# A change to a kernel

A Trainium2 kernel in raw Bass. Each change is traced through the code before it is run; then its result is given, and at the end why.

## The inputs

From the reference program:

~~~python
D_MODEL = 1024
BATCH = 1
SEQ = 512
DEPTH = 1
GRID_W = 64
CTX_LEN = 256
N_BRANCH = 4
MIX_WIDTH = D_MODEL // N_BRANCH
POOL_WINDOWS = (2, 4, 8, 16)
POOL_GROUPS = len(POOL_WINDOWS)
FNET_GROUPS = 4
HYENA_ORDER = 2
HYENA_BANDS = 16
HYENA_POS_DIM = 1 + 2 * HYENA_BANDS
HYENA_FILTER_HIDDEN = 64
HYENA_DECAY_TARGET = 1e-2
HYENA_FAST_DECAY = 0.3
HYENA_SLOW_DECAY = 1.5
HYENA_DECAY_SHIFT = 0.05
SHORT_CONV = 3
NA_HEAD_DIM = 64
NA_HEADS = MIX_WIDTH // NA_HEAD_DIM
NA_WIN_H = 8
NA_WIN_W = 16
FFN_HIDDEN = 2816
EPS = 1e-6
NEG_INF = -1e30
POOL_OFF = 0
FNET_OFF = POOL_OFF + MIX_WIDTH
HYENA_OFF = FNET_OFF + MIX_WIDTH
NA_OFF = HYENA_OFF + 3 * MIX_WIDTH
GATE_OFF = NA_OFF + 3 * MIX_WIDTH
IN_WIDTH = GATE_OFF + N_BRANCH * D_MODEL
N_MIXERS = 2
N_META = 16
FOX_HEADS = 16
FOX_HEAD_DIM = D_MODEL // FOX_HEADS
FOX_Q_BLOCK = 128
HGRN_EXPAND = 128
HGRN_HEADS = D_MODEL // HGRN_EXPAND
HGRN_DK = HGRN_EXPAND
HGRN_DV = D_MODEL // HGRN_HEADS
HGRN_CHUNK = 64
def setup_inputs(seed=0):
    out = dict(first_inputs(seed))
    for name, value in second_inputs(seed + 1).items():
        if name != "x":
            out[name + "_2"] = value
    return out
def setup_inputs(seed=0):
    import zlib
    import numpy as np
    out = dict(_drawn_inputs(seed))
    spreads = {}
    factors = {'ctx': 3.453,
     'b_mod': 4.329,
     'norm1_g': 8.0,
     'norm2_g': 7.646,
     'pool_scale': 8.0,
     'hyena_conv_b': 8.0,
     'hyena_filt_w1': 5.405,
     'hyena_filt_b1': 8.0,
     'hyena_filt_w2': 5.805,
     'hyena_filt_b2': 8.0,
     'hyena_filt_w3': 5.415,
     'hyena_filt_b3': 8.0,
     'hyena_freq': 8.0,
     'na_rpb': 8.0,
     'ffn_conv_b': 8.0,
     'attn_norm_2': 8.0,
     'ffn_norm_2': 3.906,
     'final_norm_2': 2.888,
     'fox_q_norm_2': 8.0,
     'fox_k_norm_2': 8.0}
    for name, (base, spread) in spreads.items():
        noise = np.random.default_rng([zlib.crc32(name.encode()), seed]).standard_normal(out[name].shape)
        drawn = base * np.exp(spread * noise) if base else spread * noise
        out[name] = jnp.asarray(drawn.astype(out[name].dtype))
    for name, factor in factors.items():
        out[name] = (out[name] * factor).astype(out[name].dtype)
    return out
~~~

## The kernel

This version passes the check below. Parts that the changes do not touch are left out, as marked.

~~~python
import math
import numpy as np
import concourse.bass as bass
from concourse import mybir
from concourse.alu_op_type import AluOpType as ALU
F32 = mybir.dt.float32
F32R = mybir.dt.float32r
ACT = mybir.ActivationFunctionType
AX = mybir.AxisListType
L = 512
NT = 528
ROW = 576
# ... lines 13 to 28 left out
class Tally:
# ... lines 30 to 36 left out
    def name(self, *key):
        self.value[key] = self.n
    def at(self, *key):
        return self.sem, self.value.get(key, 1) if self.counting else self.value[key]
    def last(self):
# ... lines 42 to 49 left out
class InOrder:
# ... lines 51 to 55 left out
    def act(self, o, i, f, key=(), bias=None, scale=1.0, accum=None):
        kw = {} if bias is None else {"bias": bias}
        if accum is not None:
            kw["accum_out"] = accum
        self.after_own()
        self.e.activation(o, i, f, scale=scale, **kw).then_inc(*self.done.to(*key))
    def tt(self, o, a, b, op, key=()):
        self.after_own()
        self.e.tensor_tensor(o, a, b, op).then_inc(*self.done.to(*key))
# ... lines 65 to 70 left out
    def stt(self, o, a, s, b, op0, op1, key=()):
        self.after_own()
        self.e.scalar_tensor_tensor(o, a, s, b, op0, op1).then_inc(*self.done.to(*key))
    def cp(self, o, a, key=()):
        self.after_own()
        self.e.tensor_copy(o, a).then_inc(*self.done.to(*key))
    def rcp(self, o, a, key=()):
        self.after_own()
        self.e.reciprocal(o, a).then_inc(*self.done.to(*key))
    def memset(self, o, v, key=()):
        self.after_own()
        self.e.memset(o, v).then_inc(*self.done.to(*key))
    def add_min(self, o, a, b, least, key=()):
        self.after_own()
        self.e.tensor_tensor_reduce(o, a, b, -1.0, 3.0e38, ALU.add, ALU.min, least).then_inc(*self.done.to(*key))
    def negmax(self, o, a, key=()):
        self.after_own()
        self.e.tensor_reduce(o, a, AX.X, ALU.max, negate=True).then_inc(*self.done.to(*key))
    def scan(self, o, a, b, key=()):
        self.after_own()
        self.e.tensor_tensor_scan(o, a, b, 0.0, ALU.mult, ALU.add).then_inc(*self.done.to(*key))
def build(nc, A, out):
# ... lines 93 to 96 left out
    PS = nc.alloc_psum_tensor("PS", [128, 4096], F32)
    def bank(b, n=512, p0=0, p1=128, off=0):
        return PS[p0:p1, b * 512 + off:b * 512 + off + n]
    pe, dve, acts, pool = (Tally(nc.alloc_semaphore(n)) for n in ("pe_done", "dve_done", "act_done", "pool_done"))
# ... lines 101 to 105 left out
    SM = sbt("SM", [128, 144], F32, 2880)
    CACT = sbt("CACT", [128, 16], F32, 3456)
    RST = sbt("RST", [128, 528], F32, 3520)
    FIX = 5632
    assert NV * 4 <= 960
    WS = sbt("WS", [128, 3, 2048], F32, FIX)
    WH = sbt("WH", [128, 2, 2048], F32R, FIX + 24 * U8)
    WL = sbt("WL", [128, 2, 2048], F32R, FIX + 40 * U8)
    WO = (FIX + 24 * U8, FIX + 40 * U8)
    XO = FIX + 56 * U8
    XHR = sbt("XH", [128, 8, ROW], F32R, XO)
    XLR = sbt("XL", [128, 8, ROW], F32R, XO + 32 * ROW)
    SQR = sbt("SQ", [128, 8, ROW], F32, XO + 32 * ROW)
    XH, XL, SQ = (t[:, :, ROW - NT:ROW] for t in (XHR, XLR, SQR))
    XHT, XLT, SQT = (t[:, :, ROW - L:ROW] for t in (XHR, XLR, SQR))
    ZO = XO + 64 * ROW
    HH = sbt("HH", [128, 22, L], F32R, ZO)
    HL = sbt("HL", [128, 22, L], F32R, ZO + 45056)
    X = sbt("X", [128, 8, L], F32, ZO + 90112)
    TO = ZO + 90112 + 16384
    T = [sbt(f"T{i}", [128, L], F32, TO + 2048 * i) for i in range(3)]
    assert base + TO + 6144 <= nc.sbuf_usable_end
    def zone(name, shape, dt, k):
        return sbt(name, shape, dt, ZO + int(k * U8))
# ... lines 130 to 157 left out
    HV = zone("HV", [128, 6, L], F32, 52)
# ... lines 159 to 189 left out
    NTP = [zone(f"NTP{i}", [128, 768], F32, 52 + 3 * i) for i in range(4)]
    AT = sbt("AT", [128, 4, 8], F32, 2880 + 256)
    NPT = [[zone(f"NPT0{j}", [128, 6, 2, 128], F32R, 24 + 6 * j) for j in range(2)],
# ... lines 193 to 196 left out
    MGH = zone("MGH", [128, 8, L], F32R, 16)
    MGL = zone("MGL", [128, 8, L], F32R, 32)
# ... lines 199 to 232 left out
    DECAYS = nc.dram_tensor("decays", (16, NT), F32, kind="Internal").ap()
# ... lines 234 to 236 left out
    VP = [room(f"VP{i}", [128, 5, 128], F32, 20.625 + 2.5 * i) for i in range(2)]
    SUMS = [room(f"SUMS{i}", [128, L], F32, 25.625 + 2 * i) for i in range(2)]
    E4 = zone("E4", [128, 2, 128], F32, 71.5)
# ... lines 240 to 245 stand in the diff
    SHIFTED = SM[:, 136:138]
    CA = CACT[:, :].rearrange("p (j k) -> p j k", j=2)
    MT = MODT[:, :].rearrange("p (m j) -> p m j", j=2)
    def vec(name, i=0, p0=0, p1=128):
        c = VOFF[name] + i
        return VT[p0:p1, c:c + 1]
# ... lines 252 to 257 left out
    w_in, w_mod, w_br, w_out = (rows(n) for n in ("w_in", "w_mod", "w_branch", "w_out"))
    w_up, w_dn, f_in, f_out = (rows(n) for n in ("ffn_w_up", "ffn_w_down", "fox_w_in", "fox_w_out"))
    u_in, u_out = (rows(n) for n in ("ffn_w_in", "ffn_w_out"))
    def cols(w, c, n, raw=False, k0=0, k1=8):
# ... lines 262 to 267 stand in the diff
    GATE = len(chunks)
    for dd in range(4):
        chunks += [cols(w_in, 2048 + b * 1024 + dd * 256, 256) for b in range(4)]
        chunks.append(cols(w_br, dd * 256, 256))
    OUT1 = len(chunks)
    chunks += [cols(w_out, 256 * i, 256) for i in range(4)]
    UP1 = len(chunks)
    chunks += [pairs(w_up, f) for f in range(22)]
    DN1 = len(chunks)
    chunks += [cols(w_dn, 128 * m, 128, k0=11 * h, k1=11 * h + 11) for m in range(8) for h in range(2)]
    FOXP = len(chunks)
    chunks += [cols(f_in, 256 * i, 256) for i in range(12)] + [cols(f_in, 4096, 16)]
    chunks += [cols(f_in, 256 * i, 256) for i in range(12, 16)]
# ... lines 281 to 287 stand in the diff
    RAW = 8
    ws_in = [nc.alloc_semaphore(f"ws_in{i}") for i in range(3)]
    def slot(j):
        return (j - (j > GATE)) % 3
    arrived, filled = [], [0, 0, 0]
    for j, c in enumerate(chunks):
        if j >= RAW:
# ... lines 295 to 301 stand in the diff
    def weights(j):
        nk, n = chunks[j][1:3]
        return tuple(w[:, place(j), 0:nk * n].rearrange("p (k n) -> p k n", k=nk) for w in (WH, WL))
    freed = {j: ("w", j - 2) for j in range(RAW + 2, NCH)}
    freed[PROJ] = ("w", 1)
    freed[PROJ + 1] = ("w", 3)
# ... lines 308 to 313 stand in the diff
            e.wait_ge(*dve.at("wl", GATE))
        if j in (GATE + 2, GATE + 3):
            e.wait_ge(*dve.at("na_max", 8 * (j - GATE) - 9))
        if j == UP1 + 3:
            e.wait_ge(*pe.at("shifted"))
        if j == OUT2 + 2:
            e.wait_ge(*pe.at("fx_scores", 13, 2))
        if j < RAW + 3:
# ... lines 322 to 327 stand in the diff
    def hi_chunk(a, j):
        if j >= NCH:
            return
        nk, n = chunks[j][1:3]
        a.e.wait_ge(ws_in[slot(j)], arrived[j])
        if j in freed:
            a.e.wait_ge(*pe.at(*freed[j]))
        a.act(WH[:, place(j), 0:nk * n], stage(j), ACT.Copy, key=("wh", j))
    def lo_chunk(v, j):
        if j >= NCH:
            return
        nk, n = chunks[j][1:3]
        w = WH[:, place(j), 0:nk * n].bitcast(F32)
        if j == OUT2 + 1:
            v.e.wait_ge(*pe.at("fx_scores", 15, 2))
        v.e.wait_ge(*acts.at("wh", j))
        v.tt(WL[:, place(j), 0:nk * n], stage(j), w, ALU.subtract, key=("wl", j))
    def hi_half(a, j, h):
        if h == 0:
            a.e.wait_ge(ws_in[slot(j)], arrived[j])
            a.e.wait_ge(*pe.at("gate_half", 2 * (j - GATE) - 1))
# ... lines 349 to 352 left out
    def lo_half(v, j, h):
        s = slice(1024 * h, 1024 * h + 1024)
        v.e.wait_ge(*acts.at("wh", j, h))
# ... lines 356 to 358 left out
    def mod_in_load(e, i):
        e.dma_start(MODW[i][:, :, :], w_mod[:, :, 256 * i:256 * i + 256]).then_inc(landing(f"mod_in{i}"), 16)
    LOADS = {}
    def landing(name):
        if name not in LOADS:
            LOADS[name] = nc.alloc_semaphore(f"ld_{name}")
        return LOADS[name]
    def landed(name, n=1):
        return landing(name), 16 * n
    def terms(w, wl, c, n=128, tok=(0, L), XX=(XHT, XLT), nk=8, k0=0):
        return [(w[:, k, c:c + n], wl[:, k, c:c + n], XX[0][:, k0 + k, tok[0]:tok[1]],
                 XX[1][:, k0 + k, tok[0]:tok[1]]) for k in range(nk)]
    def terms_t(w, wl, tok, XX=(XH, XL)):
        return [(XX[0][:, k, tok[0]:tok[1]], XX[1][:, k, tok[0]:tok[1]], w[:, k, :], wl[:, k, :]) for k in range(8)]
    def prod(e, o, trms, key=None, first=True, last=True):
        n = len(trms)
        for i, (lh, ll, rh, rl) in enumerate(trms):
            e.matmul(o, lh, rh, start=first and i == 0, stop=False)
            e.matmul(o, lh, rl, start=False, stop=False)
            ins = e.matmul(o, ll, rh, start=False, stop=last and i == n - 1)
        if key:
            ins.then_inc(*pe.to(*key))
# ... lines 381 to 385 left out
    def prod_by_rows(e, outs, trms, ready, key, between={}):
        for k in range(8):
            if k in between:
                between[k]()
            e.wait_ge(*ready(k))
            for o, tm in zip(outs, trms):
                lh, ll, rh, rl = tm[k]
                e.matmul(o, lh, rh, start=k == 0, stop=False)
                e.matmul(o, lh, rl, start=False, stop=False)
                ins = e.matmul(o, ll, rh, start=False, stop=k == 7)
        ins.then_inc(*pe.to(*key))
    def sums_pe(e, name, tile, n, start, stop, key, step=512):
        for i, x in enumerate(range(0, n, 128)):
            w = min(128, n - x)
            ins = e.matmul(bank(3, 1, p1=w, off=step * i), tile[:, x:x + w], ONE[:, 0:1], start=start, stop=stop)
        ins.then_inc(*pe.to(*key))
    def spread_pe(e, name, n):
        e.wait_ge(*dve.at(name, "diagonal"))
        w = min(128, n)
        e.matmul(bank(3, n), ONE[0:w, :], RST[0:w, 0:n], start=True, stop=True).then_inc(*pe.to(name, "spread"))
    def seven_pe(e, name, n):
        e.wait_ge(*dve.at(name, "sum", 6))
        sums_pe(e, name, T[2], n, True, False, (name, "sums", 6))
# ... lines 409 to 414 left out
    def square_act(a, name, k, src, n=L, tiles=T, direct=()):
        if k >= 3:
            if k - 2 in direct:
                a.e.wait_ge(*pe.at(name, "direct", k - 2))
            else:
                a.e.wait_ge(*dve.at(name, "sum", k - 2))
        a.act(tiles[2 if k == 0 else k % 2][:, 0:n], src, ACT.Square, key=(name, "square", k))
    def square_dve(v, name, k, n=L, tiles=T):
        if k == 0:
            return
        v.e.wait_ge(*acts.at(name, "square", k))
        v.tt(tiles[2][:, 0:n], tiles[2][:, 0:n], tiles[k % 2][:, 0:n], ALU.add, key=(name, "sum", k))
    def root_table_act(a):
        a.act(AT[:, 0, 7:8], ONE[:, 0:1], ACT.Sqrt)
    def root_act(a, name, n, step=512):
        w, nb = min(128, n), -(-n // 128)
        sums = PS[0:w, 1536:1536 + step * nb].rearrange("p (i c) -> p i c", c=step)[:, :, 0]
        a.e.wait_ge(*pe.at(name, "sums"))
        a.act(ST[0:w, 0:nb], sums, ACT.Sqrt, bias=SM[0:w, EPSC:EPSC + 1], scale=1.0 / D, key=(name, "root"))
    def diagonal_dve(v, name, n, before=None):
        w, nb = min(128, n), -(-n // 128)
        v.e.wait_ge(*acts.at(name, "root"))
        v.rcp(ST[0:w, 0:nb], ST[0:w, 0:nb])
        if before:
            v.e.wait_ge(*pe.at(before, "spread"))
        v.tt(RST[0:w, 0:w * nb].rearrange("p (i q) -> p i q", i=nb), ID[0:w, 0:w].unsqueeze(1).broadcast_to([w, nb, w]),
             ST[0:w, 0:nb].unsqueeze(2).broadcast_to([w, nb, w]), ALU.mult, key=(name, "diagonal"))
# ... lines 442 to 459 left out
    def xk(k):
        return X[:, k, :]
# ... lines 462 to 495 left out
    def filt3_pe(e, n):
        p, kind = divmod(n, 2)
# ... lines 498 to 506 left out
    def spectrum_pe(e, i):
        j, kind = divmod(i, 2)
# ... lines 509 to 521 left out
    def spectrum_act(a, i):
        j, kind = divmod(i, 2)
        a.e.wait_ge(*pe.at("spectrum", i, 0))
        a.act((KR, KI)[kind][:, 2 + j, :], bank(EVEN[i]), ACT.Copy, key=("spectrum", i))
    def spectrum_dve(v, i):
        j, kind = divmod(i, 2)
# ... lines 528 to 535 left out
        e.matmul(bank(0, p1=64), FW1[:, :], FT[:, :], start=True, stop=True).then_inc(*pe.to("filt1"))
# ... lines 537 to 540 left out
        e.matmul(bank(1, p1=64), FW2[:, :], FS1[0:64, :], start=True, stop=True).then_inc(*pe.to("filt2"))
# ... lines 542 to 567 left out
    def filt_dve(v, n):
        p, kind = divmod(n, 2)
# ... lines 570 to 580 left out
        sine_dve(v, bank(0, p1=64), "f_b1", 1)
        e.wait_ge(*pe.at("filt2"))
        e.wait_ge(*acts.at("sine", 1))
        sine_dve(v, bank(1, p1=64), "f_b2", 2)
# ... lines 585 to 653 left out
        for kind, op in ((0, ALU.add), (1, ALU.subtract)):
# ... lines 655 to 671 left out
        a.act(dst, src, ACT.Identity, bias=bias, scale=w1, key=key)
# ... lines 673 to 713 left out
        w, wl = weights(j)
# ... lines 715 to 827 left out
        src = HV if n == 0 else Z1
# ... lines 829 to 881 left out
        a.act(hi, full, ACT.Copy, key=key)
# ... lines 883 to 955 left out
        for hi, lo, full, what in ((Q1H, Q1L, Q1, "q_hi"), (K1H, K1L, K1, "k_hi")):
# ... lines 957 to 1047 left out
        hi, lo = NPT[g % 2]
# ... lines 1049 to 1076 left out
        w, wl = weights(j)
# ... lines 1078 to 1094 left out
        hi, lo = (z[:, 3 * x:3 * x + 3, n % 2, :] for z in NPT[(n // 2) % 2])
        return hi, lo, bank(3 + x, 384).rearrange("p (c q) -> p c q", q=128)
    def na_exp_act(a, n):
        tile, st = NTP[n % 4], AT[:, n % 4, :]
# ... lines 1099 to 1133 left out
    def na_max_dve(v, n):
        e = v.e
        h, i = n // 4, n % 4
        tile, st = NTP[n % 4], AT[:, n % 4, :]
# ... lines 1138 to 1145 left out
    def na_rcp_dve(v, n):
        st = AT[:, n % 4, :]
# ... lines 1148 to 1150 left out
    def na_dve(v):
        e = v.e
        na_rcp_dve(v, 0)
        for n in range(2, 21):
# ... lines 1155 to 1158 left out
            if 3 <= n < 19:
                for x in range(2):
                    hi, lo, src = na_parts(n - 3, x)
# ... lines 1162 to 1201 left out
    def gate_pe(e):
        drained = {n: acts.at("gate_raw", n) if n < 4 else acts.at("gate", n) for n in range(5)}
        for dd in range(4):
# ... lines 1205 to 1234 left out
            for x8 in range(8):
# ... lines 1236 to 1238 left out
                tm = [(w[:, 2 * b4 + x, 128 * m:128 * m + 128], wl[:, 2 * b4 + x, 128 * m:128 * m + 128],
# ... lines 1240 to 1311 left out
    def out1_pe(e):
        for i in range(4):
# ... lines 1314 to 1316 left out
            tm = [terms(w, wl, 128 * m, XX=(MGH, MGL)) for m in range(2)]
# ... lines 1318 to 1400 left out
    def up_pe(e, s, j0, norm, conv):
        for f in range(22):
            j = j0 + f
            w, wl = weights(j)
            e.wait_ge(*dve.at("wl", j))
            tm = [terms(w, wl, 128 * m, tok=(0, L)) for m in range(2)]
            if f == 0 and conv:
                e.wait_ge(*dve.at("out1", 5))
                raw = [terms(w, wl, 128 * m, XX=(GXH, GXL)) for m in range(2)]
                prod_by_rows(e, [up_bank(0), up_bank(1)], raw, lambda k: dve.at(norm, "raw_lo", k), (s, 1),
                             {2: lambda: eighth_pe(e, norm, L), 4: lambda: spread_pe(e, norm, L)})
            elif f == 0:
                prod_by_rows(e, [up_bank(0), up_bank(1)], tm, lambda k: dve.at(norm, "lo", k), (s, 1))
                e.wait_ge(*dve.at(norm, "sum", 7))
                sums_pe(e, norm, T[2], L, True, True, (norm, "sums"), step=1)
            elif f == 1 and conv:
                prod_by_rows(e, [up_bank(2), up_bank(3)], tm, lambda k: dve.at(norm, "lo", k), (s, 3))
            for m in range(2 if f > conv else 0):
                n = 2 * f + m
                if n >= 6 and n % 2 == 0:
                    e.wait_ge(*dve.at(s, "first", (n - 6) // 2))
                elif n >= 6:
                    e.wait_ge(*dve.at(s, "second", (n - 6) // 2))
                prod(e, up_bank(n), tm[m], (s, n))
                if n == 3 and not conv:
                    spread_pe(e, norm, L)
            pe.name("w", j)
    def up_act(a, s, j0, norm, conv):
        e = a.e
        for f in range(22):
            if f == 0 and not conv:
# ... lines 1432 to 1434 left out
                e.wait_ge(*pe.at(norm, "spread"))
                a.act(RST[:, 0:L], bank(3), ACT.Copy, key=(norm, "inverse"))
            elif f == 0:
                e.wait_ge(*pe.at(norm, "spread"))
# ... lines 1439 to 1446 left out
            if f >= 2 and conv:
                e.wait_ge(*dve.at(s, "lo", f - 2))
            if conv:
# ... lines 1450 to 1458 left out
                e.wait_ge(*dve.at(s, "first", f))
            else:
                e.wait_ge(*dve.at(s, "first", f))
# ... lines 1462 to 1466 left out
    def up_dve(v, s, j0, norm, conv):
        e = v.e
        for f in range(22):
            if f == 0 and not conv:
# ... lines 1471 to 1473 left out
                e.wait_ge(*acts.at(norm, "inverse"))
# ... lines 1475 to 1482 left out
            if conv and f == 0:
                e.wait_ge(*pe.at(s, 1))
                e.wait_ge(*acts.at(norm, "inverse"))
# ... lines 1486 to 1493 left out
            elif conv:
                e.wait_ge(*acts.at(s, "conv", f))
                conv3_dve(v, T[0][:, :], b1, vec("fconv_w", f), vec("fconv_w", 44 + f), (s, "second", f))
                e.wait_ge(*acts.at(s, "silu", f))
                v.tt(f1, f1, b0, ALU.mult, key=(s, "first", f))
            else:
                e.wait_ge(*pe.at(s, 2 * f + 1))
                v.tt(f1, b0, RST[:, 0:L], ALU.mult, key=(s, "first", f))
                v.tt(T[0][:, :], b1, RST[:, 0:L], ALU.mult)
                e.wait_ge(*acts.at(s, "silu", f))
                v.tt(f1, f1, T[0][:, :], ALU.mult, key=(s, "second", f))
            e.wait_ge(*acts.at(s, "hi", f))
            v.tt(HL[:, f, :], f1, HH[:, f, :].bitcast(F32), ALU.subtract, key=(s, "lo", f))
            if conv and f == META_AT:
# ... lines 1508 to 1513 stand in the diff
            if k >= 4:
                e.wait_ge(*dve.at(s, "x", k - 4))
            for h in range(2):
                j = j0 + 2 * k + h
                w, wl = weights(j)
                e.wait_ge(*dve.at("wl", j))
                if k == 0:
                    e.wait_ge(*dve.at(up, "lo", 11 * h + 10))
                if seven and k == 7 and h == 1:
                    seven_pe(e, seven, L)
# ... lines 1524 to 1552 stand in the diff
        for k in range(8):
            for h in range(2):
                hi_chunk(a, DN1 + 2 * k + h + 1)
            gained_act(a, "norm3", k)
            if k >= 2:
                a.e.wait_ge(*dve.at("norm3", "sum", k - 1))
            a.act((T[0] if k else T[2])[:, :], xk(k), ACT.Square, key=("normf", "square", k))
            a.act(T[1][:, :] if k else RST[:, 0:L], xk(k), ACT.Square, scale=vec("final_g", k), key=("norm3", "square", k))
# ... lines 1561 to 1585 left out
    def full_norm_dve(v, name, gain, before):
        diagonal_dve(v, name, L, before)
        v.e.wait_ge(*pe.at(name, "spread"))
        v.e.wait_ge(*acts.at(name, "gained", 6))
        v.tt(xk(0), xk(0), bank(3), ALU.mult, key=(name, "full", 0))
# ... lines 1591 to 1594 left out
        v.stt(xk(7), xk(7), vec(gain, 7), bank(3), ALU.mult, ALU.mult, key=(name, "full", 7))
    def roots_sums_pe(e):
        e.wait_ge(*dve.at("norm3", "sum", 7))
# ... lines 1598 to 1600 left out
        ins.then_inc(*pe.to("roots", "sums"))
    def roots_act(a):
        a.e.wait_ge(*pe.at("roots", "sums"))
# ... lines 1604 to 1614 left out
        for c, tile, what in ((4, T[0], "norm3"), (0, RST, "normf")):
            v.tt(tile[:, 0:L].rearrange("p (i q) -> p i q", i=4), ID[:, :].unsqueeze(1).broadcast_to([128, 4, 128]),
                 ST[:, c:c + 4].unsqueeze(2).broadcast_to([128, 4, 128]), ALU.mult, key=(what, "diagonal"))
    def roots_spread_pe(e, what):
        b, tile = (6, T[0]) if what == "norm3" else (5, RST)
        e.wait_ge(*dve.at(what, "diagonal"))
        e.matmul(bank(b), ONE[:, :], tile[:, 0:L], start=True, stop=True).then_inc(*pe.to(what, "spread"))
    def roots_turn_pe(e):
        e.wait_ge(*acts.at("inverse"))
# ... lines 1624 to 1629 left out
    def heads_pe(e, what, m, o2, first, last):
        e.wait_ge(*dve.at(what, "sq_lo", m))
# ... lines 1632 to 1636 left out
        ins.then_inc(*pe.to(what, "heads", m))
# ... lines 1638 to 1659 left out
    def foxp_pe(e):
        for i in range(4):
# ... lines 1662 to 1664 left out
            for x in range(2):
                m = 2 * i + x
                tm = terms(w, wl, 128 * x, tok=(0, L))
# ... lines 1668 to 1737 left out
        w, wl = weights(j)
# ... lines 1739 to 1743 left out
        for i in range(4):
# ... lines 1745 to 1747 left out
            for x in range(2):
# ... lines 1749 to 1753 left out
                else:
                    e.wait_ge(*acts.at("k_root"))
                    fx_rows_pe(e, 0)
                    tm = terms(w, wl, 128 * x, tok=(0, L))
# ... lines 1758 to 1786 left out
    def foxp_act(a):
# ... lines 1788 to 1816 left out
        for i in range(4):
            hi_chunk(a, FOXP + 8 + i + 1)
            for c in range(5):
# ... lines 1820 to 1822 left out
                if n == 0:
                    e.wait_ge(*pe.at("k", "heads", 7))
                    a.act(KQ[:, :], PS[0:16, 512 * 6 + HALF0:512 * 6 + HALF0 + NT], ACT.Sqrt, bias=SM[0:16, EPSC:EPSC + 1],
                          scale=1.0 / 64, key=("k_root",))
# ... lines 1827 to 1829 left out
                a.act(VF[0:rows_, c, 256 * i:256 * i + 256], bank(n % 4, 256, p1=rows_), ACT.Copy,
                      scale=SM[0:rows_, RV + c:RV + c + 1], key=("v", n))
# ... lines 1832 to 1921 left out
    QFROM = [max(0, 128 * t - 16) for t in range(5)]
    KEYS = [min(128, NT - 128 * t) for t in range(5)]
# ... lines 1924 to 2010 left out
    def fx_scores_pe(e, h):
# ... lines 2012 to 2018 left out
        for t in range(5):
            k0, k1, q0, n = 128 * t, 128 * t + KEYS[t], QFROM[t], L - QFROM[t]
# ... lines 2021 to 2107 left out
    def fx_max_dve(v, h):
# ... lines 2109 to 2114 left out
        if h >= 4:
            e.wait_ge(*landed(f"fx_shift{h % 4}", 4 * (h // 4)))
# ... lines 2117 to 2182 left out
    def out2_pe(e):
        for i in range(4):
# ... lines 2185 to 2187 left out
            tm = [terms(w, wl, 128 * m, XX=(QO, KO)) for m in range(2)]
# ... lines 2189 to 2191 left out
            else:
                for m in range(2):
# ... lines 2194 to 2196 left out
                    prod(e, out2_bank(n), tm[m], ("out2", n))
            pe.name("w", j)
    def out2_act(a):
        for i in range(4):
            if i:
                hi_chunk(a, OUT2 + i + 1)
# ... lines 2203 to 2208 stand in the diff
                lo_chunk(v, OUT2 + i + 1)
# ... lines 2210 to 2217 stand in the diff
        mix_pe(e)
        na_pe(e)
        gate_pe(e)
        out1_pe(e)
        up_pe(e, "up1", UP1, "norm2", True)
        down_pe(e, "down1", "up1", DN1)
# ... lines 2224 to 2231 stand in the diff
        front_dve(v)
        proj_dve(v)
        mix_dve(v)
        na_dve(v)
        gate_dve(v)
        out1_dve(v)
        up_dve(v, "up1", UP1, "norm2", True)
        down1_dve(v)
# ... lines 2240 to 2247 stand in the diff
        front_act(a)
        proj_act(a)
        mix_act(a)
        na_act(a)
        gate_act(a)
        out1_act(a)
        up_act(a, "up1", UP1, "norm2", True)
        down1_act(a)
# ... lines 2256 to 2263 stand in the diff
        src = A["w_mod"][512 * h:512 * h + 512, 256 * i:256 * i + 256].rearrange("(k p) n -> p k n", p=128)
        e.dma_start(MSRC[:, h, :, :], src).then_inc(landing(f"mod{h}"), 16)
    def gpsimd(e):
# ... lines 2267 to 2272 left out
        e.dma_start(CTX[:, :, :], A["ctxT"].rearrange("(k p) n -> p k n", p=128)).then_inc(landing("ctx"), 16)
        e.wait_ge(*dve.at("norm1", "lo", 7))
# ... lines 2275 to 2277 left out
        e.dma_start(CLS[:, :, :], A["four_l"].rearrange("(k p) n -> p k n", p=128)).then_inc(landing("four_l"), 16)
        e.dma_start(CC, A["four_c"].rearrange("p (k n) -> p k n", k=8)).then_inc(landing("four_c"), 16)
        e.wait_ge(*dve.at("normc", "lo", 7))
        e.wait_ge(*pe.at("norm1", "spread"))
        e.dma_start(PW[:, :, :], A["pool_wd"]).then_inc(landing("pool_wd"), 16)
        e.dma_start(CNT[:, :, :], A["inv_cnt"]).then_inc(landing("inv_cnt"), 16)
# ... lines 2284 to 2292 left out
        e.dma_start(META[:, :, :], A["metaT"].rearrange("(k p) n -> p k n", p=128)).then_inc(landing("meta"), 16)
# ... lines 2294 to 2298 left out
        e.dma_start(X[:, :, :], xsrc).then_inc(landing("x2"), 16)
        e.wait_ge(*pe.at("down1", 15))
        e.dma_start(E16[:, :, :], A["e16"]).then_inc(landing("e16"), 16)
# ... lines 2302 to 2307 stand in the diff
        load(FT[:, :], A["feats"], "feats")
        load(FW1[:, :], A["filt_w1"], "filt_w1")
        load(VT[:, :], A["vecs"], "vecs")
# ... lines 2311 to 2315 left out
        load(X[:, :, :], xsrc, "x")
# ... lines 2317 to 2338 left out
        for h in range(14):
            if h + 4 < 16:
                fx_decay_load(e, h + 4)
            if h + 4 < 16:
                fx_zero_load(e, h)
            fx_shift_load(e, h + 2)
            if h % 2 and (h + 3) // 2 < 8:
# ... lines 2346 to 2351 stand in the diff
        e.wait_ge(*landed("out", 8))
    programs = (tensor, vector, scalar, gpsimd, sync)
    for program in programs:
        program(Dry())
# ... lines 2356 to 2363 left out
def constants():
# ... lines 2365 to 2390 left out
    tt = np.arange(L)
    inv = np.zeros((128, 2, L))
    for g, win in enumerate((2, 4, 8, 16)):
        lo = np.clip(tt - win // 2, 0, L)
# ... lines 2395 to 2414 left out
def pack(x):
    A = {}
# ... lines 2417 to 2483 left out
~~~

## The check

Each version is built for the chip and then run in the instruction-level simulator with its race detector on. The run must end, and the outputs must be finite and agree with the reference within bounds. A version can fail by a data race, a semaphore race, a deadlock, NaN or inf, wrong values, a read of memory that it has not written, or a refusal by the build. The simulator fills memory that was never written with NaN and refuses most reads of bytes that still belong to an earlier tile. The race detector takes semaphore waits and drains, with what follows from them, as order. Queue order serves between TensorE's matmuls and transposes, except in the row-tile case below; on another engine it does not order a compute instruction's write after an earlier compute instruction's read, whatever the distance. It also counts as data races, when nothing orders them, two engines on one PSUM bank and 32-partition quadrant, reads included; two matmuls from different row tiles of one tiling mode into one bank and quadrant; and two Pool instructions in which different Q7 cores both read or both write the same 16 partitions, the cores being counted from each operand's start partition. A wait on an engine's compute instruction covers its earlier compute instructions. Most reads of SBUF or PSUM bytes last written under another tensor's name are refused, padding included.

## Change 1, to the kernel above

~~~diff
--- before.py
+++ after.py
@@ -240,6 +240,18 @@
     TF = room("TF", [128, L], F32, 29.625)
     QO = zone("QO", [128, 8, L], F32R, 0)
     KO = zone("KO", [128, 8, L], F32R, 16)
+    TSH, TSL = (zone(n, [128, 3, 4, 256], F32R, k) for n, k in (("TSH", 32), ("TSL", 76)))
+    TS = zone("TS", [128, 4, 4, 256], F32, 60)
+    SA = zone("SA", [128, 4, 512], F32, 52)
+    SB = zone("SB", [128, 4, 512], F32, 88)
+    UG = zone("UG", [128, 2, 512], F32, 96)
+    PC = zone("PC", [128, 4, 256], F32, 100)
+    XPARK = nc.dram_tensor("xpark", (128, 8 * L), F32, kind="Internal").ap()
+    HPARK = [nc.dram_tensor(f"hpark{i}", (128, 6 * L), F32, kind="Internal").ap() for i in range(2)]
+    def home(f):
+        return f if f < 16 else f - 11
+    def kept(f):
+        return f + 11 if 5 <= f < 11 else home(f)
     A1, AC, A2, QG, FINV, G12, RV = 0, 8, 16, 32, 40, 48, 56
     EPSC = 143
     ST = SM[:, 128:140]
@@ -262,6 +274,8 @@
         return raw, k1 - k0, n, [(0, w[:, k0:k1, c:c + n])]
     def pairs(w, f):
         return False, 8, 256, [(128 * x, w[:, :, 2816 * x + 128 * f:2816 * x + 128 * f + 128]) for x in range(2)]
+    def blocks(w, f):
+        return False, 8, 256, [(x, w[:, :, 2816 * (1 - x) + 128 * f:2816 * (1 - x) + 128 * f + 128]) for x in range(2)]
     chunks = [cols(w_mod, 256 * i, 256, raw=True) for i in range(8)]
     PROJ = len(chunks)
     chunks += [cols(w_in, 256 * i, 256) for i in range(8)]
@@ -281,7 +295,7 @@
     OUT2 = len(chunks)
     chunks += [cols(f_out, 256 * i, 256) for i in range(4)]
     UP2 = len(chunks)
-    chunks += [pairs(u_in, f) for f in range(22)]
+    chunks += [blocks(u_in, f) for f in range(22)]
     DN2 = len(chunks)
     chunks += [cols(u_out, 128 * m, 128, k0=11 * h, k1=11 * h + 11) for m in range(8) for h in range(2)]
     NCH = len(chunks)
@@ -295,7 +309,7 @@
             filled[slot(j)] += 16 * len(c[3])
         arrived.append(filled[slot(j)])
     def place(j):
-        return (j - RAW + (j > GATE) + (j > GATE + 1)) % 2
+        return (j - RAW + (j > GATE) + (j > GATE + 1) + (j >= DN2)) % 2
     def stage(j):
         nk, n = chunks[j][1:3]
         return WS[:, slot(j), 0:nk * n]
@@ -308,6 +322,7 @@
     freed[GATE + 1] = ("w", GATE)
     freed[GATE + 2] = ("w", GATE + 1)
     freed[GATE + 3] = ("na_values", 7)
+    freed[DN2] = ("up2", 21, 5)
     def load_chunk(e, j):
         raw, nk, n, parts = chunks[j]
         if j == GATE + 1:
@@ -322,6 +337,11 @@
             e.wait_ge(*pe.at("w", j - 4))
         else:
             e.wait_ge(*dve.at("wl", j - 3))
+        if UP2 <= j < DN2:
+            view = stage(j).rearrange("p (x k n) -> p x k n", x=2, k=nk)
+            for x, src in parts:
+                e.dma_start(view[:, x, :, :], src).then_inc(ws_in[slot(j)], 16)
+            return
         view = stage(j).rearrange("p (k n) -> p k n", k=nk)
         for c, src in parts:
             e.dma_start(view[:, :, c:c + src.shape[2]], src).then_inc(ws_in[slot(j)], 16)
@@ -1508,6 +1528,306 @@
                 meta_scale_dve(v)
             if conv and f == META_AT + 1:
                 meta_rest_dve(v)
+    UNIT_OF = {1: (0, 0), 6: (1, 0), 5: (1, 1), 7: (2, 0), 3: (2, 1), 4: (3, 1), 2: (3, 0)}
+    def unit(w, f, b):
+        p1 = place(UP2 + 1)
+        if b == 0:
+            return w[:, p1, 0:512] if f % 2 else w[:, p1, 1536:2048]
+        return (w[:, p1, 512:1536], w[:, 1 - p1, 0:1024], w[:, 1 - p1, 1024:2048])[b - 1]
+    def sums_of(f):
+        return SA if f == 1 else SB
+    def unit_source(f, b):
+        st = stage(UP2 + f)
+        if b == 0:
+            return st[:, 0:512]
+        if b == 3:
+            return st.rearrange("p (x n) -> p x n", x=2)[:, :, 512:1024]
+        return sums_of(f)[:, 2 * b - 2:2 * b, :].rearrange("p x n -> p (x n)")
+    def unit_cells(w, f, b):
+        u = unit(w, f, b)
+        return u.rearrange("p (x n) -> p x n", x=2) if b == 3 else u
+    def hi_unit(a, f, b):
+        if b in (0, 3):
+            a.e.wait_ge(ws_in[slot(UP2 + f)], arrived[UP2 + f])
+        else:
+            a.e.wait_ge(*pool.at("up2_s", f, b))
+        if f == 1:
+            a.e.wait_ge(*pe.at("w", UP2 - 1 if b < 2 else UP2))
+        elif b == 0 and f > 2:
+            a.e.wait_ge(*pe.at("up2", f - 2, 1))
+        elif b:
+            a.e.wait_ge(*pe.at("up2", f - 1, (5, 3, 2)[b - 1]))
+        a.act(unit_cells(WH, f, b), unit_source(f, b), ACT.Copy, key=("up2_wh", f, b))
+    def lo_unit(v, f, b):
+        v.e.wait_ge(*acts.at("up2_wh", f, b))
+        v.tt(unit_cells(WL, f, b), unit_source(f, b), unit_cells(WH, f, b).bitcast(F32), ALU.subtract,
+             key=("up2_wl", f, b))
+        if b == 3:
+            dve.name("wl", UP2 + f)
+    def sums_pool(g, f, b):
+        st = stage(UP2 + f).rearrange("p (a n) -> p a n", a=4)
+        S = sums_of(f)
+        if b == 1:
+            g.e.wait_ge(ws_in[slot(UP2 + f)], arrived[UP2 + f])
+        if f == 2 and b == 1:
+            g.e.wait_ge(*landed("x_out"))
+        if f > 1:
+            g.e.wait_ge(*dve.at("up2_wl", f - 1, b))
+        if b == 1:
+            g.tt(S[:, 1, :], st[:, 2, :], st[:, 3, :], ALU.add)
+            g.tt(S[:, 0, :], S[:, 1, :], st[:, 0, :], ALU.subtract, key=("up2_s", f, 1))
+        else:
+            g.tt(S[:, 2, :], st[:, 2, :], st[:, 0, :], ALU.subtract)
+            g.tt(S[:, 3, :], st[:, 1, :], S[:, 0, :], ALU.subtract, key=("up2_s", f, 2))
+    def rows_of(p):
+        if p in (6, 5, 7):
+            x = (6, 5, 7).index(p)
+            return TSH[:, x, :, :], TSL[:, x, :, :]
+        k0, c = {1: (0, 0), 2: (4, 0), 3: (4, 256), 4: (0, 256)}[p]
+        return XHT[:, k0:k0 + 4, c:c + 256], XLT[:, k0:k0 + 4, c:c + 256]
+    PLACE_OF = {1: (0, 0), 6: (0, 256), 5: (1, 0), 7: (1, 256), 3: (2, 0), 4: (2, 256), 2: (3, 0)}
+    def part_bank(f, p, n=256):
+        b, off = PLACE_OF[p]
+        return bank(((0, 1, 2, 3), (6, 4, 5, 7))[f % 2][b], n, off=off)
+    def part_pe(e, f, p):
+        b, x = UNIT_OF[p]
+        wh, wl = (unit(w, f, b)[:, 512 * x:512 * x + 512] for w in (WH, WL))
+        rh, rl = rows_of(p)
+        tm = [(wh[:, 128 * k:128 * k + 128], wl[:, 128 * k:128 * k + 128], rh[:, k, :], rl[:, k, :]) for k in range(4)]
+        prod(e, part_bank(f, p), tm, ("up2", f, p))
+    def up2_pe(e):
+        w, wl = (t[:, place(UP2), :].rearrange("p (x k n) -> p x k n", x=2, k=8) for t in (WH, WL))
+        e.wait_ge(*dve.at("wl", UP2))
+        tm = [terms(w[:, m], wl[:, m], 0) for m in range(2)]
+        prod_by_rows(e, [bank(1), bank(2)], tm, lambda k: dve.at("norm4", "lo", k), ("up2", 0))
+        e.wait_ge(*dve.at("norm4", "sum", 7))
+        pe.name("w", UP2)
+        sums_pe(e, "norm4", T[2], L, True, True, ("norm4", "sums"), step=1)
+        for f in range(1, 22):
+            e.wait_ge(*dve.at("up2_wl", f, 0))
+            if f > 2:
+                e.wait_ge(*dve.at("up2_c11", f - 2))
+            part_pe(e, f, 1)
+            e.wait_ge(*dve.at("up2_wl", f, 1))
+            if f == 1:
+                e.wait_ge(*dve.at("t_lo", 3))
+            part_pe(e, f, 6)
+            if f == 2:
+                e.wait_ge(*dve.at("up2_times", 0))
+            part_pe(e, f, 5)
+            e.wait_ge(*dve.at("up2_wl", f, 2))
+            part_pe(e, f, 7)
+            if f == 1:
+                spread_pe(e, "norm4", L)
+            part_pe(e, f, 3)
+            e.wait_ge(*dve.at("up2_wl", f, 3))
+            if f == 1:
+                e.wait_ge(*dve.at("t_fourth"))
+            part_pe(e, f, 4)
+            part_pe(e, f, 2)
+            pe.name("w", UP2 + f)
+    def up2_copy(a, f, p):
+        a.e.wait_ge(*pe.at("up2", f, {1: 6, 5: 7}[p]))
+        if p == 1 and f > 2:
+            a.e.wait_ge(*dve.at("up2_c11", f - 2))
+        elif p == 5 and f > 1:
+            a.e.wait_ge(*pool.at("up2_c22", f - 1))
+        elif p == 5:
+            a.e.wait_ge(*landed("x_out"))
+        a.act(first_copy(f) if p == 1 else PC[:, 1, :], part_bank(f, p), ACT.Copy, key=("up2_copy", f, p))
+    def first_copy(f):
+        return T[0][:, 256 * (f % 2):256 * (f % 2) + 256]
+    def up2_tile(f):
+        return T[1 + f % 2][:, :]
+    def up2_silu_act(a, f):
+        a.e.wait_ge(*dve.at("up2_first", f))
+        a.act(up2_tile(f), up2_tile(f), ACT.Silu, key=("up2_silu", f))
+    def up2_hi_act(a, f):
+        a.e.wait_ge(*dve.at("up2_times", f))
+        if f == 16:
+            a.e.wait_ge(*landed("h_out", 2))
+        a.act(HH[:, home(f), :], up2_tile(f), ACT.Copy, key=("up2_hi", f))
+    def up2_act(a):
+        hi_unit(a, 1, 0)
+        hi_unit(a, 1, 1)
+        root_act(a, "norm4", L, step=1)
+        hi_unit(a, 1, 2)
+        a.e.wait_ge(*pe.at("w", UP2))
+        a.e.wait_ge(*dve.at("t_fourth_full"))
+        a.act(XHT[:, 0:4, 256:512], TS[:, 3, :, :], ACT.Copy, key=("t_fourth_hi",))
+        for f in range(1, 22):
+            if f > 1:
+                hi_unit(a, f, 3)
+            if f > 1:
+                up2_silu_act(a, f - 1)
+            else:
+                hi_unit(a, 1, 3)
+            if f < 21:
+                hi_unit(a, f + 1, 0)
+            up2_copy(a, f, 1)
+            if f < 21:
+                hi_unit(a, f + 1, 1)
+            else:
+                hi_chunk(a, DN2)
+            up2_copy(a, f, 5)
+            if f == 1:
+                a.e.wait_ge(*pe.at("norm4", "spread"))
+                a.act(RST[:, 0:L], bank(3), ACT.Copy, key=("norm4", "inverse"))
+                up2_silu_act(a, 0)
+            up2_hi_act(a, f - 1)
+            if f < 21:
+                hi_unit(a, f + 1, 2)
+        up2_silu_act(a, 21)
+        up2_hi_act(a, 21)
+    def up2_combined_dve(v, f):
+        e = v.e
+        e.wait_ge(*pe.at("up2", f, 4))
+        e.wait_ge(*pool.at("up2_t", f))
+        v.tt(UG[:, :, :].rearrange("p x n -> p (x n)")[:, 256:768], part_bank(f, 3, 512),
+             PC[:, 2:4, :].rearrange("p x n -> p (x n)"), ALU.add, key=("up2_cc", f))
+        e.wait_ge(*pool.at("up2_c22", f))
+        v.tt(up2_tile(f), UG[:, 1, :], RST[:, 0:L], ALU.mult, key=("up2_first", f))
+        e.wait_ge(*pe.at("up2", f, 2))
+        v.tt(UG[:, 0, 0:256], part_bank(f, 2), first_copy(f), ALU.add, key=("up2_c11", f))
+    def up2_second_dve(v, f):
+        v.e.wait_ge(*pe.at("up2", f, 6))
+        v.e.wait_ge(*acts.at("up2_copy", f, 1))
+        if f == 1:
+            v.e.wait_ge(*landed("x_out"))
+        v.tt(PC[:, 0, :], part_bank(f, 6), first_copy(f), ALU.add, key=("up2_u2", f))
+    def up2_third_dve(v, f):
+        v.e.wait_ge(*acts.at("up2_copy", f, 5))
+        v.tt(PC[:, 3, :], part_bank(f, 7), PC[:, 0, :], ALU.add, key=("up2_u3", f))
+    def up2_times_dve(v, f):
+        v.e.wait_ge(*acts.at("up2_silu", f))
+        v.tt(up2_tile(f), up2_tile(f), bank(1) if f == 0 else UG[:, 0, :], ALU.mult, key=("up2_times", f))
+    def up2_lo_dve(v, f):
+        v.e.wait_ge(*acts.at("up2_hi", f))
+        v.tt(HL[:, home(f), :], up2_tile(f), HH[:, home(f), :].bitcast(F32), ALU.subtract, key=("up2", "lo", f))
+    def up2_dve(v):
+        e = v.e
+        lo_unit(v, 1, 0)
+        lo_unit(v, 1, 1)
+        diagonal_dve(v, "norm4", L)
+        lo_unit(v, 1, 2)
+        e.wait_ge(*acts.at("t_fourth_hi"))
+        v.tt(XLT[:, 0:4, 256:512], TS[:, 3, :, :], XHT[:, 0:4, 256:512].bitcast(F32), ALU.subtract, key=("t_fourth",))
+        for f in range(1, 22):
+            if f > 1:
+                up2_combined_dve(v, f - 1)
+            lo_unit(v, f, 3)
+            if f < 21:
+                lo_unit(v, f + 1, 0)
+            up2_second_dve(v, f)
+            if f > 1:
+                up2_times_dve(v, f - 1)
+            if f < 21:
+                lo_unit(v, f + 1, 1)
+            else:
+                lo_chunk(v, DN2)
+            up2_third_dve(v, f)
+            if f == 1:
+                e.wait_ge(*acts.at("norm4", "inverse"))
+                v.tt(up2_tile(0), bank(2), RST[:, 0:L], ALU.mult, key=("up2_first", 0))
+                up2_times_dve(v, 0)
+            up2_lo_dve(v, f - 1)
+            if f < 21:
+                lo_unit(v, f + 1, 2)
+        up2_combined_dve(v, 21)
+        up2_times_dve(v, 21)
+        up2_lo_dve(v, 21)
+    def up2_pool(g):
+        e = g.e
+        e.wait_ge(*dve.at("t", 3))
+        sums_pool(g, 1, 1)
+        sums_pool(g, 1, 2)
+        sums_pool(g, 2, 1)
+        sums_pool(g, 2, 2)
+        for f in range(1, 22):
+            e.wait_ge(*acts.at("up2_copy", f, 5))
+            e.wait_ge(*dve.at("up2_u2", f))
+            if f > 1:
+                e.wait_ge(*dve.at("up2_first", f - 1))
+            g.tt(PC[:, 2, :], PC[:, 0, :], PC[:, 1, :], ALU.add, key=("up2_t", f))
+            e.wait_ge(*dve.at("up2_u3", f))
+            g.tt(UG[:, 1, 256:512], PC[:, 3, :], PC[:, 1, :], ALU.add, key=("up2_c22", f))
+            if f + 2 < 22:
+                sums_pool(g, f + 2, 1)
+                sums_pool(g, f + 2, 2)
+    def t_first_dve(v, n):
+        v.tt(TS[:, 1, n, :], SQT[:, n, 256:512], SQT[:, n, 0:256], ALU.subtract)
+    def t_third_dve(v, i):
+        v.stt(TS[:, 2, i, :], X[:, i, 256:512], vec("ffn_g", i), SQT[:, i + 4, 256:512], ALU.mult, ALU.subtract)
+    def t_rest_dve(v, i):
+        v.stt(TS[:, 0, i, :], X[:, i, 0:256], vec("ffn_g", i), TS[:, 2, i, :], ALU.mult, ALU.subtract, key=("t", i))
+        v.stt(TS[:, 3, i, :], X[:, i + 4, 0:256], vec("ffn_g", i + 4), TS[:, 0, i, :], ALU.mult, ALU.subtract)
+    def t_hi_act(a, i):
+        a.e.wait_ge(*dve.at("t", i))
+        a.act(TSH[:, :, i, :], TS[:, 0:3, i, :], ACT.Copy, key=("t_hi", i))
+    def t_lo_dve(v, i):
+        v.e.wait_ge(*acts.at("t_hi", i))
+        v.tt(TSL[:, :, i, :], TS[:, 0:3, i, :], TSH[:, :, i, :].bitcast(F32), ALU.subtract, key=("t_lo", i))
+    def down2_pe(e):
+        for k in range(8):
+            if k >= 4:
+                e.wait_ge(*dve.at("down2", "x", k - 4))
+            for h in range(2):
+                j = DN2 + 2 * k + h
+                w, wl = weights(j)
+                e.wait_ge(*dve.at("wl", j))
+                if k == 7 and h == 1:
+                    seven_pe(e, "norm5", L)
+                tm = [(w[:, i, :], wl[:, i, :], HH[:, kept(11 * h + i), :], HL[:, kept(11 * h + i), :]) for i in range(11)]
+                if k == 0 and h == 0:
+                    e.wait_ge(*dve.at("up2", "lo", 4))
+                    prod(e, bank(0), tm[0:5], last=False)
+                    for i in range(3):
+                        e.wait_ge(*landed(f"h_in{i}", 2))
+                        prod(e, bank(0), tm[5 + 2 * i:7 + 2 * i], ("down2", 0) if i == 2 else None, first=False, last=False)
+                else:
+                    if k == 0:
+                        e.wait_ge(*dve.at("up2", "lo", 21))
+                    prod(e, bank((0, 1, 2, 7)[k % 4]), tm, ("down2", 2 * k + h), first=h == 0, last=h == 1)
+                pe.name("w", j)
+    def down2_act(a):
+        for k in range(8):
+            for h in range(2):
+                hi_chunk(a, DN2 + 2 * k + h + 1)
+            if k == 7:
+                root_table_act(a)
+            a.e.wait_ge(*dve.at("down2", "x", k))
+            square_act(a, "norm5", k, xk(k))
+            if k < 7:
+                a.act(xk(k), xk(k), ACT.Copy, scale=vec("final2_g", k), key=("norm5", "gained", k))
+    def down2_dve(v):
+        for k in range(8):
+            for h in range(2):
+                lo_chunk(v, DN2 + 2 * k + h + 1)
+            v.e.wait_ge(*pe.at("down2", 2 * k + 1))
+            v.tt(SQT[:, k % 2, :], bank((0, 1, 2, 7)[k % 4]), RST[:, 0:L], ALU.mult)
+            if k == 0:
+                v.e.wait_ge(*landed("x_in"))
+            v.tt(xk(k), xk(k), SQT[:, k % 2, :], ALU.add, key=("down2", "x", k))
+            if k < 7:
+                square_dve(v, "norm5", k)
+    def park_load(e, what):
+        if what == "x_out":
+            e.wait_ge(*dve.at("norm4", "sum", 7))
+            e.wait_ge(*dve.at("t_fourth_full"))
+            e.dma_start(XPARK.rearrange("p (k n) -> p k n", k=8), X[:, :, :]).then_inc(landing("x_out"), 16)
+        elif what == "h_out":
+            e.wait_ge(*dve.at("up2", "lo", 10))
+            for x, t in enumerate((HH, HL)):
+                e.dma_start(HPARK[x].rearrange("p (k n) -> p k n", k=6), t[:, 5:11, :].bitcast(F32)).then_inc(landing("h_out"), 16)
+        elif what == "h_in":
+            for i, p in enumerate((6, 5, 7)):
+                e.wait_ge(*pe.at("up2", 21, p))
+                for x, t in enumerate((HH, HL)):
+                    e.dma_start(t[:, 16 + 2 * i:18 + 2 * i, :].bitcast(F32), HPARK[x].rearrange("p (k n) -> p k n", k=6)[:, 2 * i:2 * i + 2, :]).then_inc(
+                        landing(f"h_in{i}"), 16)
+        else:
+            e.wait_ge(*dve.at("up2_times", 21))
+            e.dma_start(X[:, :, :], XPARK.rearrange("p (k n) -> p k n", k=8)).then_inc(landing("x_in"), 16)
     DRING = (7, 0, 1, 2)
     def down_pe(e, s, up, j0, seven=None):
         for k in range(8):
@@ -1524,29 +1844,13 @@
                 prod(e, bank(DRING[k % 4]), terms(w, wl, 0, XX=(HH, HL), nk=11, k0=11 * h), (s, 2 * k + h),
                      first=h == 0, last=h == 1)
                 pe.name("w", j)
-    def down_act(a, s, j0, norm):
-        for k in range(8):
-            for h in range(2):
-                hi_chunk(a, j0 + 2 * k + h + 1)
-            if k == 7:
-                root_table_act(a)
-            a.e.wait_ge(*dve.at(s, "x", k))
-            square_act(a, norm, k, xk(k))
-            if k < 7:
-                a.act(xk(k), xk(k), ACT.Copy, scale=vec("final2_g", k), key=(norm, "gained", k))
-    def down_dve(v, s, j0, norm):
-        for k in range(8):
-            for h in range(2):
-                lo_chunk(v, j0 + 2 * k + h + 1)
-            v.e.wait_ge(*pe.at(s, 2 * k + 1))
-            v.tt(xk(k), xk(k), bank(DRING[k % 4]), ALU.add, key=(s, "x", k))
-            if k < 7:
-                square_dve(v, norm, k)
     def gained_act(a, name, k):
         a.e.wait_ge(*dve.at(name, "gained", k))
         a.act(XHT[:, k, 0:L], SQT[:, k, 0:L], ACT.Copy, key=(name, "hi", k))
-    def gained_dve(v, name, k, gain):
+    def gained_dve(v, name, k, gain, between=None):
         v.ts(SQT[:, k, 0:L], xk(k), gain, None, ALU.mult, key=(name, "gained", k))
+        if between:
+            between(v, k % 4)
         v.e.wait_ge(*acts.at(name, "hi", k))
         v.tt(XLT[:, k, 0:L], SQT[:, k, 0:L], XHT[:, k, 0:L].bitcast(F32), ALU.subtract, key=(name, "lo", k))
     def down1_act(a):
@@ -2203,6 +2507,8 @@
             for n in (2 * i, 2 * i + 1):
                 gained_act(a, "norm4", n)
                 square_act(a, "norm4", n, xk(n))
+                if n >= 4:
+                    t_hi_act(a, n - 4)
     def out2_dve(v):
         for i in range(4):
             if i:
@@ -2210,8 +2516,14 @@
             for n in (2 * i, 2 * i + 1):
                 v.e.wait_ge(*pe.at("out2", max(n, 1)))
                 v.tt(xk(n), xk(n), out2_bank(n), ALU.add, key=("out2", n))
-                gained_dve(v, "norm4", n, vec("ffn_g", n))
+                gained_dve(v, "norm4", n, vec("ffn_g", n), t_first_dve if n < 4 else t_third_dve)
                 square_dve(v, "norm4", n)
+                if n >= 4:
+                    t_rest_dve(v, n - 4)
+                if n >= 5:
+                    t_lo_dve(v, n - 5)
+        dve.name("t_fourth_full")
+        t_lo_dve(v, 3)
     def tensor(e):
         front_pe(e)
         proj_pe(e)
@@ -2224,8 +2536,8 @@
         foxp_pe(e)
         fox_pe(e)
         out2_pe(e)
-        up_pe(e, "up2", UP2, "norm4", False)
-        down_pe(e, "down2", "up2", DN2, "norm5")
+        up2_pe(e)
+        down2_pe(e)
         mean_pe(e, "norm5", L)
     def vector(e):
         v = InOrder(e, dve)
@@ -2240,8 +2552,8 @@
         foxp_dve(v)
         fox_dve(v)
         out2_dve(v)
-        up_dve(v, "up2", UP2, "norm4", False)
-        down_dve(v, "down2", DN2, "norm5")
+        up2_dve(v)
+        down2_dve(v)
         full_norm_dve(v, "norm5", "final2_g", "norm4")
     def scalar(e):
         a = InOrder(e, acts)
@@ -2256,8 +2568,8 @@
         foxp_act(a)
         fox_act(a)
         out2_act(a)
-        up_act(a, "up2", UP2, "norm4", False)
-        down_act(a, "down2", DN2, "norm5")
+        up2_act(a)
+        down2_act(a)
         root_act(a, "norm5", L)
     xsrc = A["xT"].rearrange("(k p) n -> p k n", p=128)
     def mod_load(e, i, h):
@@ -2302,6 +2614,7 @@
         e.dma_start(E2[:, :, :], A["e2"]).then_inc(landing("e2"), 16)
         e.dma_start(E4[:, :, :], A["e4"]).then_inc(landing("e4"), 16)
         fox_pool(g)
+        up2_pool(g)
     def sync(e):
         def load(dst, src, name):
             e.dma_start(dst, src).then_inc(landing(name), 16)
@@ -2346,6 +2659,13 @@
                 fx_pair_load(e, (h + 3) // 2)
         for j in range(OUT2 + 1, NCH):
             load_chunk(e, j)
+            if j == UP2 + 2:
+                park_load(e, "x_out")
+            if j == UP2 + 14:
+                park_load(e, "h_out")
+            if j == DN2 + 2:
+                park_load(e, "h_in")
+                park_load(e, "x_in")
         for k in range(8):
             e.wait_ge(*dve.at("norm5", "full", k))
             e.dma_start(out[128 * k:128 * k + 128, :], X[:, k, :]).then_inc(landing("out"), 16)
~~~

### Trace

1. Hunks.
- New zones in units of U8: TSH 32, TSL 76, TS 60, SA 52, SB 88, UG 96, PC 100; DRAM XPARK, HPARK; `home`, `kept`.
- `blocks`, a new layout for the UP2 chunks and loads; `place` flips from DN2; `freed[DN2]`.
- The up2 programs on PE, ACT, DVE and Pool use all eight banks, T[0..2], RST, WH/WL units; new down2 programs; `park_load`.
- `down_act` and `down_dve` go; `gained_dve` gains `between`; out2 builds TS, TSH, TSL.

2. Byte map. WS is 3×2048×4 = 24576 = 24·U8, so U8 = 1024. HH covers 0–44 KiB, HL 44–88, X 88–104.
- TSH 32–44 is HH rows 16–21; TSL 76–88 is HL rows 16–21.
- TS 60–76 is HL rows 8–15; SA 52–60 is HL rows 4–7.
- SB 88–96, UG 96–100 and PC 100–104 lie on X. No growth.
- QO 0–16 and KO 16–32 end below TSH.

3. Are stale names read? h rows 0–15 are written by `up2_hi_act` and `up2_lo_dve` under HH/HL; f=16..21 go to rows 5–10; `h_in` fills rows 16–21 under HH/HL. `kept(5)`=16, `kept(10)`=21, `kept(16)`=5, all consistent. X returns through `x_in` before `xk(0)` is read, by `landed("x_in")` at k==0. In UG, `up2_cc` writes flat 256:768, `up2_c11` writes 0:256, Pool writes 768:1024; `up2_first` waits `up2_c22`, and `up2_times(f)` follows `up2_c11(f)` on DVE. Closed.

4. X against its overlays. `x_out` waits `norm4 sum 7` (covers the ACT squares) and `t_fourth_full` (covers DVE reads). Pool's first SB write waits `landed("x_out")` at f==2; PC writes on ACT and DVE wait it at f==1. `x_in` waits `up2_times 21`, which follows `up2_combined_dve(21)`, itself behind Pool's `up2_c22 21`. Ordered.

5. HL rows against SA, TS. HL row 4 is written by DVE in trip 5, after `lo_unit(1,2)` and its wait on ACT's read of SA. TS is last read by ACT `t_fourth_hi`, which DVE waits on. `h_out` waits `up2 lo 10`; ACT waits `landed("h_out", 2)` at f==16, and `up2_lo_dve(16)` waits that ACT copy. `h_in` i waits product 6, 5, 7 of f=21, matching TSH index i (two HH rows each). Closed.

6. PSUM, even f banks (0,1,2,3), odd f (6,4,5,7); products 1,6 share slot 0; 5,7 slot 1; 3,4 slot 2; 2 slot 3.
- Slot 0: ACT copies after PE product 6; `up2_u2` waits the ACT copy. PE reuses at f+2 after `up2_c11 f`, later on DVE than `up2_u2 f`, `up2_u3 f` and `up2_cc f`. All four slots close.
- Slot 1: `up2_u3` waits `up2_copy f 5`, which waits product 7.
- f=0 in banks 1, 2: f=2 product 5 waits `up2_times 0`, after `up2_first 0`.
- Bank 3: sums, root, diagonal, spread, inverse form a chain. f=2 product 2 follows the `up2_times 0` wait, behind `inverse`.
- `up2_first 0` reads bank 2 after `inverse`, after the spread, after `("up2", 0)`.
- f=1 writes banks 4–7 after `norm4 sum 7`, past all out2 reads on DVE.
Every `part_pe` product opens with start=True and groups run one after another; the PSUM page of the Trainium skill states that `first_mm` clears bits, not data, so the neighbouring half survives.

7. down2 banks 0, 1, 2, 7. k=0 writes bank 0 after `wl DN2`, issued in DVE trip 21 after `up2_combined_dve(20)` and all f=20 reads. Bank 7 (k=3) follows `up2 lo 21`. The group of k=0 spans h=0 and h=1 with one start. SQT[k%2] lies on XL, last read by product 2 of f=21, before `down2 1`. `seven_pe` uses banks 3 to 6, as before.

8. Weight units. p1 = `place(UP2+1)`. Unit 0 for even f sits at 1536:2048 of p1, free after chunk UP2−1; `hi_unit(2,0)` follows `hi_unit(1,0)`'s wait. Unit 1 reuse waits product 5, unit 2 product 3, unit 3 product 2 of f−1, the last readers by UNIT_OF. `hi_unit(1,2)` waits `w UP2`. Flipped `place(DN2)` equals p1 (22 even, plus 1), freed by product 5 of f=21. DN2+1 takes `freed` = `w DN2−1`, after product 2; DN2+2 takes `w DN2`. Stage reloads wait `wl j−3`, named after `lo_unit(f,3)`; Pool's stage reads are covered through `lo_unit(f,2)` ← `hi_unit` ← `up2_s`.

9. SB reuse. `sums_pool(f,1)` waits `up2_wl f−1 1`, covering ACT and DVE reads. `sums_pool(f,2)` reads S[0] after its own write (`after_own`). Pool reads of PC: ACT rewrites PC[1] after `up2_c22 f−1`; DVE rewrites PC[0], PC[3] after `up2_combined_dve(f−1)`, which waits `up2_c22`. Pool rewrites PC[2] and UG[1] after `up2_first f−1`. Does `up2_cc f` overwrite UG[0] before `up2_times(f−1)`? Same engine, earlier trip, with `after_own`. Pool touches no PSUM.

10. T tiles. `first_copy(1)` writes T[0], last read by `norm4 sum 6`; covered through product 6 ← `sum 7`. `up2_first 0` writes T[1]; `up2_first 1` writes T[2], read by `sums_pe`, earlier in the PE stream than product 4. `up2_tile(f)` reuse follows `up2_lo_dve(f−2)`. In down2, square k=0 writes T[2] after `down2 x 0`, past `up2_lo 21`. RST: `inverse` follows the spread.

11. Deadlock? Trip 1: ACT `hi_unit(1,3)` needs `w UP2`; `hi_unit(2,1)` needs Pool `up2_s 2 1` (x_out, `up2_wl 1 1`) and product 5 of f=1, which needs `t_lo 3`; available. Product 3 needs the spread, needing `diagonal`, available. `hi_unit(2,3)` needs product 2 of f=1, needing `t_fourth`. Sync: `h_out` after load UP2+14 (waits `wl UP2+11`) needs `lo 10`, in trip 11; fine. Load DN2+2 waits `wl DN2−1`; then `h_in`, `x_in` wait on f=21, independent of down2. DVE's `lo_chunk(DN2+1)` is reachable. Pool's `sums_pool(f+2,1)` needs `up2_wl f+1 1`, before `up2_u3 f`; b=2 needs `lo_unit(f+1,2)`, needing product 3 of f. No cycle.

12. Values. Stage: a0=U_lo, a1=U_hi, a2=G_lo, a3=G_hi. With B11,B12,B21,B22 the scaled rows (k half, token half): S1=a2+a3, S2=S1−a0, unit 2 holds a2−a0 and a1−S2. T1=B12−B11; TS2 holds B12−B22=−T3; TS0=B11−TS2=B22−B12+B11=T2; TS3=B21−T2=−T4.
- P1=a0·B11, P6=S2·T2, P5=S1·T1, P7=(a2−a0)(−T3)=S3·T3, P3=S4·B22, P4=a3·(−T4), P2=a1·B21.
- C11=P1+P2; U2=P1+P6; C12=P3+U2+P5; C21=U3+P4 (sign absorbed); C22=U3+P5. This is the Winograd form.
- Flat 256:768 holds C12 then C21: up second half, gate first half. Correct.
- Block x=0 loads offset 2816 and is unactivated; silu goes to offset 0. In the old code `f1` comes from b0, offset 0, consistent. For f=0, bank 2 is block 1, the gate.
- The inverse norm now applies once after down2; RST stays intact until `diagonal_dve("norm5")`, waiting `norm4 spread`. Linear in tokens, so valid.
- XHT[0:4,256:512] is overwritten after `w UP2`; B12 is otherwise unused.

13. Open points. out2 writes TS from n=0 over zones of the attention phase; the fox lines that order this are left out. F32R-to-F32 DMAs use `bitcast`. Semaphore count grows by six. The riskiest access is the bank reuse at f+2, closed by `e.wait_ge(*dve.at("up2_c11", f - 2))`. A pass is expected.

Verdict before the run: it passes the check (chance of passing: 66 in 100).

### Result

The version passed the check. It also gave the right result on a Trainium2 chip.

## Why change 1 passed

A near version failed with a data race:

~~~text
PsumBankConflict: PSUM bank conflict (core 0): DVE READ(PS) and the earlier Activation READ(PS) both use PSUM bank 4, partitions 0-31, and nothing orders them: the earlier instruction is Activation instruction #684 and engine DVE is only synchronized with Activation instructions through #683.
Prior Instruction I-15343 : ACT Activation wait:S[act_done]>=683 out=[dt.float32@PC_219_set+256:[[1024, 128], [1, 256]]] in=[dt.float32@PS_set+2048:[[4096, 128], [1, 256]], 0, 1, 0] func=ActivationFunctionType.Copy  update:S[act_done]++1
[cut]
~~~

From that version to this one:

~~~diff
--- before.py
+++ after.py
@@ -1697,5 +1697,5 @@
         v.tt(PC[:, 0, :], part_bank(f, 6), first_copy(f), ALU.add, key=("up2_u2", f))
     def up2_third_dve(v, f):
-        v.e.wait_ge(*pe.at("up2", f, 7))
+        v.e.wait_ge(*acts.at("up2_copy", f, 5))
         v.tt(PC[:, 3, :], part_bank(f, 7), PC[:, 0, :], ALU.add, key=("up2_u3", f))
     def up2_times_dve(v, f):
~~~

The tightest place is the PSUM packing in `PLACE_OF`: two products share a bank, and two engines drain them. Products 5 and 7 sit at offsets 0 and 256 of bank 4 for odd f, bank 1 for even f. ACT's `up2_copy(a, f, 5)` reads the first half into `PC[:, 1, :]`; DVE's `up2_third_dve` reads the second.

The rule stands in the message and in the Trainium skill's page "PSUM — Partial Sum Buffer": two engines on one bank and quadrant collide, read against read and disjoint columns included. The two agree.

The near version waited only on `pe.at("up2", f, 7)`. ACT's copy waits on the same product, so both reads were released together. I-15343 reads `PS_set+2048` (4 × 512, product 5) into `PC` at +256, which is that copy, likely at f=1. The DVE instruction is cut; it is likely `up2_u3`. DVE's last ACT wait there is in `lo_unit(v, f + 1, 1)`, on the `hi_unit` just before the copy, which fits #683 against #684.

The line `v.e.wait_ge(*acts.at("up2_copy", f, 5))` puts DVE after ACT's read. It also covers product 7, because the copy waits `{1: 6, 5: 7}[p]`. The near version on a chip: not run.

The trace in hindsight. Step 6 decided it: "`up2_u3` waits `up2_copy f 5`, which waits product 7" is the line the near version lacked. Step 13 ranked the f+2 bank reuse as riskiest instead.

Step 5 is false in "TS is last read by ACT `t_fourth_hi`": DVE's `t_fourth` subtraction reads `TS[:, 3, :, :]` after it. The later HL writes are DVE's own, ordered by `after_own`. Step 12 is too broad in "The inverse norm now applies once after down2": `up2_first` still multiplies the gate by `RST` before the silu, and only the up half's factor moves to `down2_dve`.

These steps rested on left-out lines: 2 (U8 inferred), 9 (body of `after_own`), 12 (`b0`), 13 (fox zones under TS). The pass settles the doubt about TS over the fox zones and the gate/up assignment.

To carry over. When a change packs two matmul outputs into one PSUM bank and the same quadrants, and different engines drain the halves, check that waits or drains order one read after the other, as the wait on `up2_copy` does here. A shared wait on the PE product orders neither read against the other.
